# A change to a kernel

A Trainium2 kernel in raw Bass. Each change is traced through the code before it is run; then its result is given, and at the end why.

## The inputs

From the reference program:

~~~python
D_MODEL = 1024
BATCH = 1
SEQ = 256
DEPTH = 2
DEC_BATCH = 8
DEC_SEQ = 4
PAST_LEN = 1024
PAGE_SIZE = 128
N_A_LAYERS = DEPTH // 2
N_B_LAYERS = DEPTH - N_A_LAYERS
N_DENSE = (DEPTH + 1) // 2
N_MOE = DEPTH // 2
A_HEADS = 8
A_DQK = D_MODEL // (2 * A_HEADS)
A_DV = D_MODEL // A_HEADS
A_CHUNK = 64
GATE_CAP = 15.0
A_PROJ = A_HEADS * (2 * A_DQK + 2 * A_DV + 2)
B_HEADS = 8
Q_LORA = 384
KV_LORA = 256
NOPE_DIM = 128
ROPE_DIM = 64
B_DV = 128
ROPE_THETA = 10000.0
Q_BLOCK = 128
SOFTMAX_SCALE = (NOPE_DIM + ROPE_DIM) ** -0.5
D_FF = 2752
N_EXPERTS = 8
TOP_K = 2
D_FF_EXPERT = 3584
EPS = 1e-6
kernel_name = "yoco_mlstm_mla_moe_step"
~~~

The reference program's inputs, by name, type and shape:

~~~text
x_prompt: float32 [1, 256, 1024]
x_sample: float32 [8, 4, 1024]
state_C: float32 [1, 8, 8, 64, 128]
state_n: float32 [1, 8, 8, 64]
state_m: float32 [1, 8, 8]
cache_ckv: float32 [80, 128, 256]
cache_krope: float32 [80, 128, 64]
page_table: int32 [8, 8]
g_norm_a: float32 [1, 1024]
w_in_a: float32 [1, 1024, 3088]
b_gate_a: float32 [1, 16]
g_head_a: float32 [1, 8, 128]
w_out_a: float32 [1, 1024, 1024]
g_kv: float32 [1024]
w_dkv: float32 [1024, 320]
g_ckv: float32 [256]
w_uk: float32 [256, 8, 128]
w_uv: float32 [256, 8, 128]
g_norm_b: float32 [1, 1024]
w_dq: float32 [1, 1024, 384]
g_q: float32 [1, 384]
w_uq: float32 [1, 384, 1536]
w_o_b: float32 [1, 1024, 1024]
g_ffn_d: float32 [1, 1024]
w_gate_d: float32 [1, 1024, 2752]
w_up_d: float32 [1, 1024, 2752]
w_down_d: float32 [1, 2752, 1024]
g_ffn_m: float32 [1, 1024]
w_router: float32 [1, 1024, 8]
w_gate_m: float32 [1, 8, 1024, 3584]
w_up_m: float32 [1, 8, 1024, 3584]
w_down_m: float32 [1, 8, 3584, 1024]
g_final: float32 [1024]
~~~

## The kernel

This version passes the check below. Parts that the changes do not touch are left out, as marked.

~~~python
import math
from contextlib import ExitStack
import concourse.bass as bass
from concourse import mybir
F32 = mybir.dt.float32
I32 = mybir.dt.int32
U32 = mybir.dt.uint32
F32R = mybir.dt.float32r
P = 128
D = 1024
DC = D // P
TP = 256
NB, NS = 8, 4
TS = NB * NS
T = TP + TS
# ... lines 16 to 20 left out
NOPE, ROPE = 128, 64
CKV = 256
CT = CKV // P
# ... lines 24 to 26 left out
PAGE = 128
NPG = 8
PAST = NPG * PAGE
FF = 2752
FT = (FF + P - 1) // P
FLAST = FF - (FT - 1) * P
E = 8
FE = 3584
CW = 512
CE = FE // CW
KD = CW // P
SLOTS = 7
# ... lines 39 to 52 stand in the diff
G0, GROWS = {}, 0
for _name, _rows in GAINS:
    G0[_name] = GROWS
    GROWS += _rows
CONSTS = [("ident", P), ("ones", P), ("pmask", P), ("smask", (NB // 4) * TS), ("cos", T), ("sin", T),
          ("rot", ROPE), ("bsel", NB), ("eps", 1), ("one", 1)]
# ... lines 59 to 65 stand in the diff
    C0[_name] = (CCOLS, _cols)
    CCOLS += _cols
# ... lines 68 to 74 left out
def build(nc, i, out):
# ... lines 76 to 78 left out
    with ExitStack() as ctx:
        ctx.enter_context(nc.allow_non_contiguous_dma(reason="state vectors and gate biases: a few KiB in all"))
        def sb(name, shape, dt=F32):
            return ctx.enter_context(nc.sbuf_tensor(name, shape, dt))
        def sem(name):
# ... lines 84 to 91 stand in the diff
        cs = sb("cs", [P, CCOLS])
        gT = sb("gT", [P, GROWS])
        wg = sb("wg", [P, DC, 2 * H])
        cols = sb("cols", [P, 16])
        tiny = sb("tiny", [H, 32])
        ints = sb("ints", [1, 8], I32)
        pages = sb("pages", [1, NB * NPG], I32)
        with nc.sbuf_tensor("arena", [P, ARENA], F32) as arena:
# ... lines 100 to 109 stand in the diff
        def c(name, rows=P):
            a, n = C0[name]
            return cs[0:rows, a:a + n]
        def mc(name):
            a, n = M0[name]
            return arena[:, MAT + a:MAT + a + n]
        def gain(name, k):
            return gT[:, G0[name] + k:G0[name] + k + 1]
        def area(at, *dims, rows=P):
            n = 1
            for d in dims:
                n *= d
            v = arena[0:rows, at:at + n]
            if len(dims) == 2:
                return v.rearrange("p (a b) -> p a b", a=dims[0])
            if len(dims) == 3:
                return v.rearrange("p (a b d) -> p a b d", a=dims[0], b=dims[1])
            return v
        ident, ones = c("ident"), c("ones")
# ... lines 129 to 184 left out
        acc_sq = area(0, DC, T)
        def stdv(k):
# ... lines 187 to 198 stand in the diff
        rt = area(8192, 544)
        taken = [0]
# ... lines 201 to 205 left out
        lg, mk, pos, oh1, oh2, top, idf = (table(3, E) for _ in range(7))
        gk, cnt, fl, cum, nf, posI = table(3, 2), table(E), table(2 * E), table(2 * E), table(8), table(3, ITEMS + 1)
        sel, part16 = table(EXTRA, 2 * E), table(EXTRA, 2 * E)
        kb, pos2, rB, row, rsel = table(EXTRA), table(3, 2 * E), table(E), table(3, E), table(3, E)
        rowf = table(2, 3)
        wide48 = area(6144, 3, EXTRA, 2 * E)
        idx = sb("idx", [P, 1], U32)
        outrow = sb("outrow", [P, 2, 3], U32)
        idu = sb("idu", [P, 3, 8], U32)
        names = """ld_const ld_x ld_gain ld_tiny ld_wg ld_state ld_ac ld_pages ld_wr ld_gf
# ... lines 216 to 219 left out
            ckv_raw ckv_ready kr_ready cq_raw cq_ready ss2_full std2_ready sq2_ready
            uk_ready qn_ready rr_ready qr_ready rot_full ql_ready
# ... lines 222 to 228 stand in the diff
        ck_full = [sem(f"ck_full{b}") for b in range(NB)]
        cr_full = [sem(f"cr_full{b}") for b in range(NB)]
        w_full = [sem(f"w_full{k}") for k in range(SLOTS)]
        half_full = [sem(f"half_full{k}") for k in range(HALVES)]
# ... lines 233 to 268 left out
        CH = {name: n for n, (name, _) in enumerate(chunks)}
        slot_of = [0, 1, 4, 5, 2, 3, 6] + [n % 4 for n in range(CH["uq0"] + 1 - SLOTS)] + [4, 5, 6, 0]
        arrive, slot_sum, behind = [], [0] * SLOTS, []
        for n, (_, parts) in enumerate(chunks):
# ... lines 273 to 275 left out
        release = {}
# ... lines 277 to 284 left out
        FGU = len(FHALF)
# ... lines 286 to 294 left out
        def f_consumed(h):
            if h < FGU:
                last = min(2 * (h // 2) + 2, FT)
# ... lines 298 to 300 left out
        elsewhere = {"uv": rflat[:, 18688:18688 + 2 * H * DV], "wo0": rflat[:, 20736:20736 + SLOTW],
                     "wo1": arena[:, 13248:13248 + SLOTW]}
        def home(name):
# ... lines 304 to 316 stand in the diff
            return (half_full[place(h % IH)], it * (16 * IH // HALVES) + 16 * (h // HALVES + 1))
        NU = 2 * H
        def filler(u):
            return range(GB * CG * u // NU, GB * CG * (u + 1) // NU)
        def turned_by_a(n):
# ... lines 322 to 333 stand in the diff
            n_ga, n_gd = [0], [0]
            def arrived(name):
                pe.wait_ge(w_full[slot_of[CH[name]]], arrive[CH[name]])
# ... lines 337 to 358 left out
            def split_product(o, a, b, start, stop):
                pe.matmul(o, a[0], b[0], start=start, stop=False)
                pe.matmul(o, a[1], b[0], start=False, stop=False)
                return pe.matmul(o, a[0], b[1], start=False, stop=stop)
            def sum_squares(k, chunks_, sq, first):
                if k:
                    pe.wait_ge(S["std_ready"], k)
                for m in range(chunks_):
                    pe.wait_ge(S["sq_ready"], first + m + 1)
# ... lines 368 to 371 left out
            pe.transpose(bank[4][:, 0:GROWS], Dh[0][0:GROWS, 0:P], ident[0:GROWS, 0:GROWS]).then_inc(S["gt_full"], 1)
# ... lines 373 to 540 left out
            for h in range(FGU, len(FHALF)):
                pe.wait_ge(S["f_lo"], h + 1)
                w = [fview(wpart[:, h % STAGES, part, :], h) for part in range(2)]
                first = (h - FGU) % 2 == 0
# ... lines 545 to 632 left out
            def cache_group(n):
# ... lines 634 to 643 left out
                part, half = g // 2, g % 2
# ... lines 645 to 776 left out
            tri = mc("tri")
            for t0, tn, tt in TOK:
                ins = product(bank[4][:, 32 + tt * E:32 + (tt + 1) * E],
                              [(ones, mk[:, s, :]) for s in range(tt)] + [(tri, mk[:, tt, :])])
            ins = product(bank[4][:, 64:64 + E], [(ones, mk[:, s, :]) for s in range(3)])
# ... lines 782 to 862 stand in the diff
            def link(ins):
                chain[0] += 1
                ins.then_inc(S["dchain"], 1)
                v.wait_ge(S["dchain"], chain[0])
            def low(dst, src, high):
                return v.tensor_tensor(dst, src, high.bitcast(F32), ALU.subtract)
# ... lines 869 to 887 left out
            v.tensor_scalar(tiny[:, 2:4], tiny[:, 0:2], 1.0 / CAP, None, ALU.mult).then_inc(S["bg_ready"], 1)
# ... lines 889 to 904 left out
            def step(row, t):
# ... lines 906 to 925 left out
            v.tensor_scalar(rM, rM, -1.0, None, ALU.mult).then_inc(S["rows_ready"], 1)
# ... lines 927 to 962 left out
            def weights(h):
                v.wait_ge(S["exp_done"], h + 1)
                s, w = bank[2 + h % 2], Wt[h % 2]
                v.tensor_tensor(w[:, 0:TP + P], Dh[h % 2][:, 0:TP + P], s[:, 0:TP + P], ALU.mult)
                v.tensor_tensor(Ws[h % 4], Dh[h % 2][0:TS, TP + P:WM], s[0:TS, TP + P:WM],
                                ALU.mult).then_inc(S["W_made"], 1)
# ... lines 969 to 1030 left out
            def f_split(h):
                name, a0, w = FHALF[h]
                v.wait_ge(S["f_hi"], h + 1)
                dst, high = (fview(wpart[:, h % STAGES, part, :], h) for part in (1, 0))
# ... lines 1035 to 1126 left out
            def p_weights(u):
                keys = (units[u][1] + 1) * P
                p = prob2[u % 2][:, 0:keys]
                v.tensor_scalar(p, p, reciprocal_sum(u, P), None, ALU.mult).then_inc(S["p_ready"], 1)
# ... lines 1131 to 1146 left out
            def cache_evac(n):
                v.wait_ge(S["tp_full"], n + 1)
                j, part, half = n // CG % GB, n % CG // 2, n % 2
# ... lines 1150 to 1161 left out
            def s_out(g, rs):
                v.wait_ge(S["av_full"], g + 1)
                v.tensor_scalar(osb, bank[4][:, 0:CKV], rs, None, ALU.mult).then_inc(S["os_ready"], 1)
            def turned(g):
                v.wait_ge(S["ol_full"], NU + g + 1)
                v.tensor_copy(qls[:, :, g * GB:(g + 1) * GB, :].rearrange("p a b n -> p a (b n)"),
                              bank[2][:, 0:CT * P].rearrange("p (a n) -> p a n", a=CT)).then_inc(S["ol_ready"], 1)
# ... lines 1169 to 1181 left out
            s_weights(1)
            s_out(1, rs)
# ... lines 1184 to 1196 stand in the diff
                    for half in range(2):
                        o = in_d()
# ... lines 1199 to 1205 stand in the diff
                link(v.max(top[:, tt, :], lg[:, tt, :]))
                link(v.max_index(idu[:, tt, :], top[:, tt, :], lg[:, tt, :]))
# ... lines 1208 to 1212 left out
            v.tensor_tensor(mk, mk, mc("valid").unsqueeze(2).to_broadcast([P, 3, E]), ALU.mult).then_inc(S["mask_ready"], 1)
# ... lines 1214 to 1219 left out
            link(v.tensor_copy(posI[:, :, 0:E], pos))
            def one_hots(item):
                for tt in range(3):
# ... lines 1223 to 1231 stand in the diff
            slot_tokens(1)
            link(v.tensor_tensor_scan(cum, fl, mc("kbase"), 0.0, ALU.add, ALU.min))
# ... lines 1234 to 1237 left out
            link(v.tensor_tensor(sel, extras(cum), mc("jidx").rearrange("p (j x) -> p j x", j=EXTRA), ALU.is_equal))
            link(v.tensor_tensor(sel, sel, extras(fl), ALU.mult))
            link(v.tensor_tensor(part16, sel, extras(mc("eidx")), ALU.mult))
            link(v.reduce_sum(nf[:, 1:1 + EXTRA], part16, AX.X))
            v.tensor_copy(ints[0:1, 0:2 + EXTRA], nf[0:1, 0:2 + EXTRA]).then_inc(S["tables_ready"], 1)
            link(v.tensor_tensor(part16, sel, extras(mc("kbase")), ALU.mult))
            link(v.reduce_sum(kb, part16, AX.X))
            link(v.tensor_copy(pos2.rearrange("p a (e k) -> p a e k", k=2), pos.unsqueeze(3).to_broadcast([P, 3, E, 2])))
            link(v.tensor_tensor(wide48, pos2.unsqueeze(2).to_broadcast([P, 3, EXTRA, 2 * E]),
                                 sel.unsqueeze(1).to_broadcast([P, 3, EXTRA, 2 * E]), ALU.mult))
            link(v.reduce_sum(posI[:, :, E:E + EXTRA], wide48, AX.X))
            link(v.tensor_tensor(posI[:, :, E:E + EXTRA], posI[:, :, E:E + EXTRA], kb.unsqueeze(1).to_broadcast([P, 3, EXTRA]),
# ... lines 1250 to 1270 stand in the diff
            for k, oh in enumerate((oh1, oh2)):
                link(v.tensor_tensor(rsel, oh, row, ALU.mult))
# ... lines 1273 to 1299 stand in the diff
                    ins = v.scalar_tensor_tensor(out=acc[0:tn, tt, :], in0=expert_out[0:tn, k, tt, :], scalar=gk[0:tn, tt, k:k + 1],
                                                 in1=acc[0:tn, tt, :], op0=ALU.mult, op1=ALU.add)
# ... lines 1302 to 1304 left out
            for t0, tn, tt in TOK:
                v.wait_ge(S["fin_ss"], tt + 1)
                s = cols[0:tn, 8 + tt:9 + tt]
                link(v.reciprocal(s, s))
                v.scalar_tensor_tensor(out=acc[0:tn, tt, :], in0=acc[0:tn, tt, :], scalar=s, in1=gfin[0:tn, :],
                                       op0=ALU.mult, op1=ALU.mult).then_inc(S["fin_ready"], 1)
        @block.scalar
        def _(a):
# ... lines 1313 to 1318 left out
            def link(ins):
                n_link[0] += 1
                ins.then_inc(S["achain"], 1)
                a.wait_ge(S["achain"], n_link[0])
# ... lines 1323 to 1326 left out
            def high(dst, src):
                return a.activation(dst, src, ACT.Copy)
            def squares(chunks_, src, dst, sem_, first, m0=0):
                for m in range(m0, m0 + chunks_):
                    a.wait_ge(S[sem_], first + m + 1)
# ... lines 1332 to 1344 left out
            for m in range(HP):
                o = in_a()
                a.activation(qT[:, m, :], o[:, 0:T], ACT.Copy, scale=DK ** -0.5).then_inc(S["ga_free"], 1)
# ... lines 1348 to 1360 left out
            def gate_copy(m):
                a.wait_ge(S["og_full"], m + 1)
                a.activation(oT[:, m, :], bank[0][:, 0:T], ACT.Copy).then_inc(S["og_free"], 1)
# ... lines 1364 to 1417 left out
            for h in range(len(FHALF)):
# ... lines 1419 to 1427 left out
                if h % 2 and 3 <= h < FGU + 2:
                    for f in (h - 3, h - 2):
                        rows = P if f < FT - 1 else FLAST
                        a.wait_ge(S["gd_free"], GD_FFN + f + 1)
                        high(hp[0:rows, 0, f, :], sg[f % 3][0:rows, :]).then_inc(S["hp_hi"], 1)
# ... lines 1433 to 1442 left out
            for h in range(H):
# ... lines 1444 to 1447 left out
                a.activation(qn[h % 2], o[:, 0:T], ACT.Copy).then_inc(S["ga_free"], 1)
                o = in_a()
                a.activation(rtmp[h % 2], o[0:ROPE, 0:T], ACT.Copy).then_inc(S["ga_free"], 1)
# ... lines 1451 to 1458 left out
            def cache_evac(n):
                a.wait_ge(S["tp_full"], n + 1)
                j, part, half = n // CG % GB, n % CG // 2, n % 2
# ... lines 1462 to 1470 left out
            def s_weights(g):
                a.wait_ge(S["pt_full"], NU + 3 * g + 1)
                a.activation(PTs[:, 0:4 * P], bank[2][:, :], ACT.Copy).then_inc(S["pta_ready"], 1)
            def uv_evac(h):
                a.wait_ge(S["uv_full"], h + 1)
                a.activation(xn[:, h, 0:TP], bank[h % 2][:, 0:TP], ACT.Copy).then_inc(S["uv_free"], 1)
# ... lines 1477 to 1491 left out
            s_exp(1)
            for h in range(2, H):
# ... lines 1494 to 1539 stand in the diff
                link(a.activation(xtk[0:tn, tt, :], acc[0:tn, tt, :], ACT.Square, accum_out=s))
                a.activation(s, s, ACT.Sqrt, bias=c("eps", tn), scale=1.0 / D).then_inc(S["fin_ss"], 1)
        @block.gpsimd
        def _(g):
# ... lines 1544 to 1548 left out
                g.dma_start(Ce[r:r + DK, j, :, DV], st_n[:, h].rearrange("b k -> k b")).then_inc(S["ld_state"], 16)
            g.wait_ge(S["gates_full"], 1)
# ... lines 1551 to 1557 stand in the diff
                g.dma_start(out[2][0, 0].rearrange("(g a) k v -> a k g v", a=2)[par], Cp[rows, :, 0:DV]).then_inc(S["stored"], 16)
                g.dma_start(out[3][0, 0].rearrange("(g a) k -> a k g", a=2)[par], Cp[rows, :, DV]).then_inc(S["stored"], 16)
# ... lines 1560 to 1566 left out
            def load_rotary(b):
                with g.Fori(0, NPG) as j:
                    page = g.value_load(pages[0:1, bass.ds(j + b * NPG, 1)], min_val=0, max_val=i["cache_krope"].shape[0] - 1)
                    g.dma_start(crk[b][:, bass.ds(j, 1), :],
                                i["cache_krope"][bass.ds(page, 1), :, :].rearrange("g p c -> p g c")).then_inc(cr_full[b], 16)
            g.wait_ge(S["stored"], 16 * STORES_A)
            g.wait_ge(S["gd_full"], GD_FFN + FT)
            g.wait_ge(S["hp_lo"], FT)
# ... lines 1575 to 1580 left out
            g.wait_ge(*release[CH["uk"]])
            load_rotary(5)
            g.wait_ge(S["gd_free"], GD_QL)
            for n, (dst_c, dst_r) in enumerate(((out[5][0], out[6][0]), (out[10], out[11]))):
                for dst, a0, a1 in ((dst_c, 0, CKV), (dst_r, CKV, CKV + ROPE)):
                    if n == 0:
                        g.dma_start(dst.rearrange("(t p) c -> p t c", p=P), ctok[:, 0:2, a0:a1]).then_inc(S["kv_stored"], 16)
                    else:
                        g.dma_start(dst.rearrange("b s c -> (b s) c"), ctok[0:TS, 2, a0:a1]).then_inc(S["kv_stored"], 16)
            g.wait_ge(*release[CH["uq1"]])
# ... lines 1591 to 1594 left out
            g.dma_start(gfin, i["g_final"].rearrange("(a n) -> a n", a=1).to_broadcast([P, D])).then_inc(S["ld_gf"], 16)
            g.dma_start(arena[:, MAT:MAT + MCOLS], i["mconst"]).then_inc(S["ld_gf"], 16)
            g.wait_ge(S["kv_stored"], 64)
# ... lines 1598 to 1604 stand in the diff
            fetch_tokens(1)
            g.wait_ge(S["tables_ready"], 1)
            n_items = g.value_load(ints[0:1, 0:1], min_val=E, max_val=ITEMS)
# ... lines 1608 to 1614 stand in the diff
            for t0, tn, tt in TOK:
                for k in range(2):
                    g.indirect_dma_start(expert_out[0:tn, k, tt, :], None, ys[:, :],
                                         bass.IndirectOffsetOnAxis(ap=outrow[0:tn, k, tt:tt + 1], axis=0)).then_inc(out_full[tt], 16)
# ... lines 1619 to 1621 left out
        def _(sp):
            sp.dma_start(xtok[:, 0, :], i["x_prompt"][0, 0:P, :]).then_inc(S["ld_x"], 16)
            sp.dma_start(xtok[:, 1, :], i["x_prompt"][0, P:TP, :]).then_inc(S["ld_x"], 16)
            sp.dma_start(xtok[0:TS, 2, :], i["x_sample"].rearrange("b s d -> (b s) d")).then_inc(S["ld_x"], 16)
            sp.dma_start(cs[:, :], i["const"]).then_inc(S["ld_const"], 16)
            for name, rows in GAINS:
# ... lines 1628 to 1630 left out
                sp.dma_start(Dh[0][G0[name]:G0[name] + rows, 0:P], src).then_inc(S["ld_gain"], 16)
            def load_cache(b):
                with sp.Fori(0, NPG) as j:
                    page = sp.value_load(pages[0:1, bass.ds(j + b * NPG, 1)], min_val=0, max_val=i["cache_ckv"].shape[0] - 1)
                    sp.dma_start(ctk[b][:, bass.ds(j, 1), :],
                                 i["cache_ckv"][bass.ds(page, 1), :, :].rearrange("g p c -> p g c")).then_inc(ck_full[b], 16)
            for n, (name, parts) in enumerate(chunks):
                if name == "dd4":
                    sp.wait_ge(S["gd_full"], GD_FFN + FT)
                    sp.wait_ge(S["hp_lo"], FT)
                    sp.wait_ge(S["stored"], 16 * STORES_A)
                    sp.wait_ge(S["ld_pages"], 16)
                    load_cache(0)
                    load_cache(1)
                if name == "wo0":
                    for b in range(2, 5):
                        load_cache(b)
                    sp.wait_ge(*release[CH["uk"]])
                    load_cache(5)
                    sp.wait_ge(*release[CH["uq1"]])
                    load_cache(6)
                    sp.wait_ge(S["gd_full"], GD_QL + CT * H)
                    load_cache(7)
                if name in ("wo0", "wo1"):
                    sp.wait_ge(S["av_full"], 1)
                elif name in ("uq1", "uv"):
                    sp.wait_ge(S["gd_full"], GD_CKV)
                elif n >= SLOTS:
                    sp.wait_ge(*release[behind[n]])
                for k, w, at, rows, src in parts:
# ... lines 1661 to 1668 stand in the diff
                    src = w[bass.ds(e, 1), j * CW + half * CW // 2:j * CW + (half + 1) * CW // 2, :]
# ... lines 1670 to 1691 stand in the diff
                item_first(it, it + 1)
            item_rest(E - 1, E - 1)
            def expert(number):
# ... lines 1695 to 1707 stand in the diff
                sp.dma_start(dst, acc[0:tn, tt, :]).then_inc(S["outs"], 16)
            sp.wait_ge(S["outs"], 48)
            sp.wait_ge(S["stored"], 16 * STORES_A)
# ... lines 1711 to 1717 left out
def shape_constants():
# ... lines 1719 to 1722 left out
    parts = {
# ... lines 1724 to 1730 left out
    half = ROPE // 2
# ... lines 1732 to 1734 left out
    pos = np.concatenate([np.arange(TP), PAST + t % NS]).astype(f)
    inv = (f(10000.0) ** (-np.arange(half, dtype=f) / f(half))).astype(f)
    ang = (pos[:, None] * inv[None, :]).astype(f)
    for name, fn in (("cos", np.cos), ("sin", np.sin)):
        tab = fn(ang).astype(f).T
        parts[name] = np.concatenate([tab, tab, np.zeros((P - ROPE, T))])
# ... lines 1741 to 1749 stand in the diff
    tri = np.where(r[:, None] <= r[None, :], 0.0, NEG)
    own = np.full((P, TS), NEG)
# ... lines 1752 to 1778 left out
~~~

## The check

Each version is built for the chip and then run in the instruction-level simulator with its race detector on. The run must end, and the outputs must be finite and agree with the reference within bounds. A version can fail by a data race, a semaphore race, a deadlock, NaN or inf, wrong values, a read of memory that it has not written, or a refusal by the build. The simulator fills memory that was never written with NaN and refuses most reads of bytes that still belong to an earlier tile.

## Change 1, to the kernel above

~~~diff
--- before.py
+++ after.py
@@ -39,14 +39,17 @@
 SLOTW = DC * CW
 ARENA = 18368
 HALFW = SLOTW // 2
-HALVES = 7
+HALVES = 14
 STAGES = 3
-ORDER = [("gate", 0), ("up", 0)] + [(kind, j + (kind != "down")) for j in range(CE - 1) for kind in ("gate", "up", "down")]
-ORDER += [("down", CE - 1)]
-IH = 2 * len(ORDER)
+TCAP = 96
+STRIPS = TCAP // 32
+GATED = [[(kind, j, half) for half in range(2) for kind in ("gate", "up")] for j in range(CE)]
+DOWNS = [[("down", j, half) for half in range(2)] for j in range(CE)]
+ORDER = GATED[0] + sum((GATED[j + 1] + DOWNS[j] for j in range(CE - 1)), []) + DOWNS[CE - 1]
+IH = len(ORDER)
 EPS = 1e-6
 NEG = -1e30
-EXTRA = 4
+EXTRA = 5
 ITEMS = E + EXTRA
 GAINS = [("g_norm_a", DC), ("g_head_a", H), ("g_ffn_d", DC), ("g_kv", DC), ("g_norm_b", DC), ("g_ffn_m", DC),
          ("g_ckv", CT), ("g_q", QT)]
@@ -59,7 +62,7 @@
 GB = 4
 GROUPS = NB // GB
 CG = 6
-MCONSTS = [("tri", P), ("iota", P), ("eidx", 2 * E), ("kbase", 2 * E), ("jidx", 4 * 2 * E), ("ebase", E), ("xbase", E),
+MCONSTS = [("tri", P), ("iota", P), ("eidx", 2 * E), ("kbase", 2 * E), ("jidx", EXTRA * 2 * E), ("ebase", E), ("xbase", E),
            ("tok", 3), ("valid", 3)]
 C0, CCOLS = {}, 0
 for _name, _cols in CONSTS:
@@ -84,8 +87,9 @@
             return ctx.enter_context(nc.semaphore(name))
         with nc.sbuf_tensor("ring", [P, SLOTS, SLOTW], F32) as ring:
             pass
-        mring = sb("mring", [P, HALVES, HALFW])
-        sb("gap", [P, 4 * SLOTW - HALVES * HALFW])
+        with nc.sbuf_tensor("mring", [P, HALVES, HALFW], F32) as mring:
+            pass
+        sb("slots03", [P, 4 * SLOTW])
         wpart = sb("wpart", [P, STAGES, 2, HALFW], F32R)
         xT = sb("xT", [P, DC, T])
         xn = sb("xn", [P, DC, T])
@@ -100,10 +104,7 @@
             pass
         with nc.sbuf_tensor("ffparts", [P, 2 * (FT + DC) * T], F32R) as ffparts:
             pass
-        sb("below", [P, ARENA - 3 * D - 4 * CW])
-        ybuf = sb("ybuf", [P, D])
-        xgp = sb("xgp", [P, 2, D], F32R)
-        hhp = sb("hhp", [P, 2, 2, CW], F32R)
+        sb("below", [P, ARENA])
         bank = [ctx.enter_context(nc.psum_tensor(f"bank{n}", [P, 512], F32)) for n in range(5)]
         wide = ctx.enter_context(nc.psum_tensor("wide", [P, 3 * 512], F32))
         bank += [wide[:, 512 * n:512 * (n + 1)] for n in range(3)]
@@ -187,12 +188,15 @@
             return den if k == 0 else area(9600 if 2 <= k <= 4 else 6912, T)
         acc = area(0, 3, D)
         xtk = area(3072, 3, D)
-        xg = [xgp[:, part, :].rearrange("p (a b) -> p a b", a=DC) for part in range(2)]
+        ybuf = area(13248, D)
+        xg = area(14272, DC, TCAP)
+        hhT = [area(15040, KD, TCAP), area(15424, KD, TCAP)]
+        ub = [area(15808, CW), area(16320, CW)]
         hh = [area(7168, CW), area(7680, CW)]
         Pm = area(10240, 3, P)
         xgt = area(3072, D)
         xs = nc.dram_tensor("xs", [T, D], F32, kind="Internal").ap()
-        ys = nc.dram_tensor("ys", [ITEMS * P, D], F32, kind="Internal").ap()
+        ys = nc.dram_tensor("ys", [ITEMS * TCAP, D], F32, kind="Internal").ap()
         expert_out = mring[:, 3:6, :].rearrange("p h n -> p (h n)").rearrange("p (k t n) -> p k t n", k=2, t=3)
         gfin = area(9216, D)
         sl = [area(6144, CW), area(6656, CW)]
@@ -222,7 +226,7 @@
             sc_full max_ready p_exp p_ready pt_full pt_ready pta_ready ol_full ol_ready av_full os_ready tp_full tpa_free tpd_free
             uv_full uv_free uvs_full uvs_ready
             lg_full mask_ready rank_full tables_ready p_made
-            f_hi f_lo f_used xp_hi xp_lo hp_hi hp_lo hi_ready lo_ready used silu_done hh_hi xg_hi y_hi gu_done misc_full m_full xg_ready gk_exp fin_ss kv_stored misc_free y_free
+            f_hi f_lo f_used xp_hi xp_lo hp_hi hp_lo used silu_done y_hi gu_done u_summed turn_full turn_free slot_full tok_full xg_ready gk_exp fin_ss kv_stored y_free
             xs_stored idx_made xgt_full y_stored acc_ready
             dchain achain fin_sq fin_ready outs""".split()
         S = {n: sem(n) for n in names}
@@ -304,13 +308,6 @@
             return elsewhere.get(name, ring[:, slot_of[CH[name]], :])
         def wview(name, k, n):
             return home(name)[:, 0:k * n].rearrange("p (c n) -> p c n", c=k)
-        SHARED = CE + 1 + 2
-        def shared_at(it, use):
-            return it * SHARED + 3 + use + 1
-        def freed_at(it, use):
-            return it * (SHARED - 1) + 2 + use + 1
-        def turn_use(j):
-            return j if j == 0 else j + 1
         def place(h):
             return h % HALVES
         def loaded(it, h):
@@ -322,12 +319,8 @@
             return n + 1 if n < GB * CG else GB * CG + (n - GB * CG) // 2 + 1
         def turned_by_d(n):
             return (n - GB * CG - 1) // 2 + 1
-        def stage(h):
-            return h % STAGES
-        def turn_at(j):
-            return 2 * ORDER.index(("gate", j + 1)) + 1 if j < CE - 1 else 2 * ORDER.index(("down", j - 1)) + 1
-        def after(kind, j):
-            return STAGES + 2 * (ORDER.index((kind, j)) + 1)
+        def consumed(steps):
+            return ORDER.index(steps[-1]) + 1
         block = ctx.enter_context(nc.Block())
         @block.tensor
         def _(pe):
@@ -782,81 +775,73 @@
             ins.then_inc(S["rank_full"], 1)
             def slots():
                 for t0, tn, tt in TOK:
-                    ins = pe.matmul(bank[7][:, 0:1], Pm[0:tn, tt, :], mc("tok")[0:tn, tt:tt + 1], start=(tt == 0), stop=(tt == 2))
-                ins.then_inc(S["misc_full"], 1)
-            def tokens(half):
+                    ins = pe.matmul(bank[7][0:TCAP, CW - 1:CW], Pm[0:tn, tt, 0:TCAP], mc("tok")[0:tn, tt:tt + 1], start=(tt == 0), stop=(tt == 2))
+                ins.then_inc(S["slot_full"], 1)
+            def tokens():
+                for m in range(DC):
+                    ins = pe.transpose(bank[(7, 1)[m // 4]][:, m % 4 * TCAP:(m % 4 + 1) * TCAP],
+                                       xgt[0:TCAP, m * P:(m + 1) * P], ident[0:TCAP, 0:TCAP])
+                ins.then_inc(S["tok_full"], 1)
+            def strip(q):
+                return slice(32 * q, 32 * q + 32)
+            def twin_products(oX, oY, x, wA, wB, first, last):
+                for c in range(2):
+                    for q in range(STRIPS):
+                        pe.matmul(oX[strip(q), :], x[:, c, strip(q)], wA[c], start=(first and c == 0), stop=(last and c == 1))
+                    pe.matmul(oX[strip(3), :], x[:, c, strip(2)], wB[c], start=(first and c == 0), stop=(last and c == 1))
                 for q in range(4):
-                    m = half * 4 + q
-                    ins = pe.transpose(bank[6 + half][:, q * P:(q + 1) * P], xgt[:, m * P:(m + 1) * P], ident)
-                ins.then_inc(S["misc_full"], 1)
+                    ins = pe.matmul(oY[strip(q), :], x[:, q // 2, strip(q % 2)], wB[q // 2], start=first, stop=last)
+                return ins
             pe.wait_ge(S["p_made"], 1)
             slots()
+            pe.wait_ge(S["idx_made"], 1)
             pe.wait_ge(S["xgt_full"], 16)
-            tokens(0)
-            tokens(1)
+            tokens()
             pe.wait_ge(S["tables_ready"], 1)
             n_items = pe.value_load(ints[0:1, 0:1], min_val=E, max_val=ITEMS)
-            def free(it, use):
-                if use == 1:
-                    pe.wait_ge(S["xg_ready"], it + 1)
-                else:
-                    pe.wait_ge(S["misc_free"], freed_at(it, use - 2 + (use == 0)))
             with pe.Fori(0, n_items) as it:
-                def parts(h, a):
-                    pe.wait_ge(S["lo_ready"], it * IH + h + 1)
-                    return [wpart[:, stage(h), part, :].rearrange("p (c n) -> p c n", c=a) for part in range(2)]
-                def rows(kind, j, o, between=None):
-                    for half in range(2):
-                        if half and between:
-                            between()
-                        w = parts(2 * ORDER.index((kind, j)) + half, DC // 2)
-                        for q in range(DC // 2):
-                            m = half * DC // 2 + q
-                            ins = split_product(o, [x[:, m, :] for x in xg], [p[:, q, :] for p in w], m == 0, m == DC - 1)
-                        ins.then_inc(S["used"], 1)
-                def gate(j, between=None):
-                    pe.wait_ge(S["gu_done"], it * CE + 1 + max(0, j - 1))
-                    rows("gate", j, bank[j % 2][:, :], between)
-                def up(j, between=None):
-                    rows("up", j, bank[2 + j % 2][:, :], between)
+                def weights(step, chunks_):
+                    h = ORDER.index(step)
+                    pe.wait_ge(*loaded(it, h))
+                    return mring[:, place(h), :].rearrange("p (c n) -> p c n", c=chunks_)
+                def gate_up(j, half):
+                    if half == 0:
+                        pe.wait_ge(S["gu_done"], it * CE + 1 + max(0, j - 1))
+                    wg_, wu = (weights(step, DC // 2) for step in GATED[j][2 * half:2 * half + 2])
+                    for c in range(0, DC // 2, 2):
+                        m = half * DC // 2 + c
+                        ins = twin_products(bank[j % 2], bank[2 + j % 2], xg[:, m:m + 2, :], [wg_[:, c + n, :] for n in range(2)],
+                                            [wu[:, c + n, :] for n in range(2)], m == 0, m == DC - 2)
+                    ins.then_inc(S["used"], 2)
                 def turn(j):
                     pe.wait_ge(S["gu_done"], it * CE + 1 + j + 1)
-                    free(it, turn_use(j))
                     for q in range(KD):
-                        ins = pe.transpose(bank[6 + turn_use(j) % 2][:, q * P:(q + 1) * P], hh[j % 2][:, q * P:(q + 1) * P], ident)
-                    ins.then_inc(S["misc_full"], 1)
+                        ins = pe.transpose(bank[6 + j % 2][:, q * TCAP:(q + 1) * TCAP], hh[j % 2][0:TCAP, q * P:(q + 1) * P],
+                                           ident[0:TCAP, 0:TCAP])
+                    ins.then_inc(S["turn_full"], 1)
                 def down(j):
-                    pe.wait_ge(S["misc_free"], freed_at(it, turn_use(j)))
-                    for half in range(2):
-                        w = parts(2 * ORDER.index(("down", j)) + half, KD // 2)
-                        for q in range(KD // 2):
-                            m = half * KD // 2 + q
-                            for n in range(2):
-                                ins = split_product(bank[4 + n][:, :],
-                                                    [hhp[:, j % 2, part, m * P:(m + 1) * P] for part in range(2)],
-                                                    [p[:, q, n * CW:(n + 1) * CW] for p in w],
-                                                    j == 0 and m == 0, j == CE - 1 and m == KD - 1)
+                    pe.wait_ge(S["turn_free"], it * CE + j + 1)
+                    for half, step in enumerate(DOWNS[j]):
+                        w = weights(step, KD // 2)
+                        ins = twin_products(bank[4], bank[5], hhT[j % 2][:, 2 * half:2 * half + 2, :], [w[:, n, 0:CW] for n in range(2)],
+                                            [w[:, n, CW:D] for n in range(2)], j == 0 and half == 0, j == CE - 1 and half == 1)
                         ins.then_inc(S["used"], 1)
-                pe.wait_ge(S["misc_free"], freed_at(it, -1))
-                gate(0, lambda: pe.wait_ge(S["xg_ready"], it + 1))
-                up(0)
+                pe.wait_ge(S["xg_ready"], it + 1)
+                gate_up(0, 0)
+                gate_up(0, 1)
                 for j in range(CE - 1):
-                    gate(j + 1)
+                    gate_up(j + 1, 0)
                     turn(j)
-                    up(j + 1)
+                    gate_up(j + 1, 1)
                     if j == 0:
                         pe.wait_ge(S["p_made"], it + 2)
-                        free(it, 1)
                         slots()
                         pe.wait_ge(S["y_free"], it + 1)
                     down(j)
                 turn(CE - 1)
                 pe.wait_ge(S["xgt_full"], it * 16 + 32)
-                free(it, SHARED - 2)
-                tokens(0)
+                tokens()
                 down(CE - 1)
-                free(it, SHARED - 1)
-                tokens(1)
         @block.vector
         def _(v):
             chain = [0]
@@ -1184,13 +1169,8 @@
             turned(1)
             v.wait_ge(S["uvs_full"], 1)
             v.tensor_copy(xn[:, :, TP:T], bank[3][:, 0:H * TS].rearrange("p (h t) -> p h t", h=H)).then_inc(S["uvs_ready"], 1)
-            def split(it, h):
-                v.wait_ge(S["hi_ready"], it * IH + h + 1)
-                low(wpart[:, stage(h), 1, :], mring[:, place(h % IH), :], wpart[:, stage(h), 0, :]).then_inc(S["lo_ready"], 1)
             for m in range(DC):
                 add_residual(m)
-                if 4 <= m < 4 + STAGES:
-                    split(0, m - 4)
             normalise(5, DC, xT, "g_ffn_m", xn, "xn_ready")
             for dst in (xtk, acc):
                 for t0, tn, tt in TOK:
@@ -1199,7 +1179,7 @@
                         free_d(v.tensor_copy(dst[0:tn, tt, half * CW:(half + 1) * CW], o[0:tn, :]))
             v.wait_ge(S["lg_full"], 1)
             v.wait_ge(S["ld_gf"], 32)
-            link(v.memset(rt[:, 0:408], 0.0))
+            link(v.memset(rt[:, :], 0.0))
             link(v.tensor_copy(lg[:, 0:2, :], bank[4][:, 0:2 * E].rearrange("p (a b) -> p a b", a=2)))
             link(v.tensor_copy(lg[0:TS, 2, :], bank[4][0:TS, 2 * E:3 * E]))
             for tt in range(3):
@@ -1223,9 +1203,8 @@
                     ins = v.tensor_scalar(Pm[:, tt, :], mc("iota"), posI[:, tt, item], None, ALU.is_equal)
                 return ins
             def slot_tokens(full):
-                v.wait_ge(S["misc_full"], full)
-                v.tensor_scalar(idx[:, :], bank[7][:, 0:1], float(T - 1), None, ALU.min).then_inc(S["idx_made"], 1)
-                v.memset(cols[0:1, 15:16], 0.0).then_inc(S["misc_free"], 1)
+                v.wait_ge(S["slot_full"], full)
+                v.tensor_scalar(idx[0:TCAP, :], bank[7][0:TCAP, CW - 1:CW], float(T - 1), None, ALU.min).then_inc(S["idx_made"], 1)
             one_hots(slice(0, 1)).then_inc(S["p_made"], 1)
             pairs = lambda a: a.rearrange("p (e k) -> p e k", k=2)
             link(v.tensor_tensor(pairs(fl), cnt.unsqueeze(2).to_broadcast([P, E, 2]), pairs(mc("kbase")), ALU.is_gt))
@@ -1250,21 +1229,21 @@
                                  ALU.subtract))
             v.wait_ge(S["tables_ready"], 1)
             n_items = v.value_load(ints[0:1, 0:1], min_val=E, max_val=ITEMS)
-            def take_tokens(half, count):
-                v.wait_ge(S["xg_hi"], count)
-                cut = slice(half * CW, (half + 1) * CW)
-                low(xgp[:, 1, cut], bank[6 + half][:, :], xgp[:, 0, cut]).then_inc(S[("misc_free", "xg_ready")[half]], 1)
-            take_tokens(0, 1)
-            take_tokens(1, 2)
+            def take_tokens(count):
+                v.wait_ge(S["tok_full"], count)
+                for half in range(2):
+                    ins = v.tensor_copy(xg[:, half * DC // 2:(half + 1) * DC // 2, :],
+                                        bank[(7, 1)[half]][:, 0:4 * TCAP].rearrange("p (a b) -> p a b", a=4))
+                ins.then_inc(S["xg_ready"], 1)
             v.memset(cols[0:1, 12:13], 0.0).then_inc(S["gu_done"], 1)
-            v.memset(cols[0:1, 11:12], 0.0).then_inc(S["used"], STAGES)
             v.memset(cols[0:1, 13:14], 0.0).then_inc(S["y_free"], 1)
+            take_tokens(1)
             v.wait_ge(S["gk_exp"], 1)
             link(v.tensor_scalar(gk[:, :, 0:1], gk[:, :, 1:2], 1.0, None, ALU.add))
             link(v.reciprocal(gk[:, :, 0:1], gk[:, :, 0:1]))
             link(v.tensor_tensor(gk[:, :, 1:2], gk[:, :, 1:2], gk[:, :, 0:1], ALU.mult))
-            link(v.scalar_tensor_tensor(out=rB, in0=pairs(cum)[:, :, 0], scalar=float(P), in1=mc("xbase"), op0=ALU.mult, op1=ALU.add))
-            link(v.tensor_scalar(row, pos, float(P), None, ALU.is_ge))
+            link(v.scalar_tensor_tensor(out=rB, in0=pairs(cum)[:, :, 0], scalar=float(TCAP), in1=mc("xbase"), op0=ALU.mult, op1=ALU.add))
+            link(v.tensor_scalar(row, pos, float(TCAP), None, ALU.is_ge))
             link(v.tensor_tensor(row, row, rB.unsqueeze(1).to_broadcast([P, 3, E]), ALU.mult))
             link(v.tensor_tensor(row, row, pos, ALU.add))
             link(v.tensor_tensor(row, row, mc("ebase").unsqueeze(1).to_broadcast([P, 3, E]), ALU.add))
@@ -1273,27 +1252,26 @@
                 link(v.reduce_sum(rowf[:, k, :], rsel, AX.X))
             link(v.tensor_scalar(outrow[:, :, :], rowf, 0.0, None, ALU.max))
             with v.Fori(0, n_items) as it:
-                for h in range(STAGES, IH + STAGES):
-                    split(it, h)
-                    for j in range(CE):
-                        first = 2 * ORDER.index(("up", j))
-                        if h == first + 3:
-                            v.wait_ge(S["silu_done"], it * CE + j + 1)
-                            v.wait_ge(S["used"], it * IH + after("up", j))
-                            v.tensor_tensor(hh[j % 2], sl[j % 2], bank[2 + j % 2][:, :], ALU.mult).then_inc(S["gu_done"], 1)
-                        if h == min(turn_at(j) + 3, IH - 1):
-                            v.wait_ge(S["hh_hi"], it * CE + j + 1)
-                            low(hhp[:, j % 2, 1, :], bank[6 + turn_use(j) % 2][:, :], hhp[:, j % 2, 0, :]).then_inc(S["misc_free"], 1)
-                    if h == 6:
-                        one_hots(bass.ds(it + 1, 1)).then_inc(S["p_made"], 1)
-                    if h == 11:
-                        slot_tokens(shared_at(it, 1))
-                    if h == IH:
-                        take_tokens(0, it * 2 + 3)
-                    if h == IH + 1:
-                        v.wait_ge(S["y_hi"], it + 1)
-                        v.tensor_copy(ybuf[:, CW:D], bank[5][:, :]).then_inc(S["y_free"], 1)
-                        take_tokens(1, it * 2 + 4)
+                def hidden(j):
+                    u = ub[j % 2]
+                    v.wait_ge(S["silu_done"], it * CE + j + 1)
+                    v.tensor_tensor(u[0:64, :], u[0:64, :], bank[2 + j % 2][0:64, :], ALU.add).then_inc(S["u_summed"], 1)
+                    v.wait_ge(S["u_summed"], it * CE + j + 1)
+                    v.tensor_tensor(hh[j % 2][0:TCAP, :], sl[j % 2][0:TCAP, :], u[0:TCAP, :], ALU.mult).then_inc(S["gu_done"], 1)
+                def turned(j):
+                    v.wait_ge(S["turn_full"], it * CE + j + 1)
+                    v.tensor_copy(hhT[j % 2], bank[6 + j % 2][:, 0:KD * TCAP].rearrange("p (a b) -> p a b", a=KD)).then_inc(S["turn_free"], 1)
+                hidden(0)
+                one_hots(bass.ds(it + 1, 1)).then_inc(S["p_made"], 1)
+                for j in range(1, CE):
+                    turned(j - 1)
+                    if j == 1:
+                        slot_tokens(it + 2)
+                    hidden(j)
+                turned(CE - 1)
+                take_tokens(it + 2)
+                v.wait_ge(S["y_hi"], it + 1)
+                v.tensor_tensor(ybuf[0:64, CW:D], ybuf[0:64, CW:D], bank[5][0:64, :], ALU.add).then_inc(S["y_free"], 1)
             for t0, tn, tt in TOK:
                 v.wait_ge(out_full[tt], 32)
                 for k in range(2):
@@ -1494,46 +1472,26 @@
                 uv_evac(h)
             s_weights(1)
             squares(4, xT, acc_sq, "gd_free", GD_MOE - DC)
-            for name in ("uv", "wo0"):
-                a.wait_ge(*release[CH[name]])
-            for h in range(STAGES):
-                a.wait_ge(*loaded(0, h))
-                high(wpart[:, stage(h), 0, :], mring[:, place(h), :]).then_inc(S["hi_ready"], 1)
             squares(4, xT, acc_sq, "gd_free", GD_MOE - DC, 4)
             root(5, D)
             a.wait_ge(S["mask_ready"], 2)
             a.activation(gk[:, :, 1:2], gk[:, :, 1:2], ACT.Exp).then_inc(S["gk_exp"], 1)
-            def take_tokens(half, full, count):
-                a.wait_ge(S["misc_full"], full)
-                a.activation(xgp[:, 0, half * CW:(half + 1) * CW], bank[6 + half][:, :], ACT.Copy).then_inc(S["xg_hi"], 1)
-            def split(it, h):
-                a.wait_ge(*loaded(it, h))
-                a.wait_ge(S["used"], it * IH + h + 1)
-                a.activation(wpart[:, stage(h), 0, :], mring[:, place(h % IH), :], ACT.Copy).then_inc(S["hi_ready"], 1)
             a.wait_ge(S["kv_stored"], 64)
-            take_tokens(0, shared_at(0, -2), 1)
-            take_tokens(1, shared_at(0, -1), 2)
             a.wait_ge(S["tables_ready"], 1)
             n_items = a.value_load(ints[0:1, 0:1], min_val=E, max_val=ITEMS)
             with a.Fori(0, n_items) as it:
-                for h in range(STAGES, IH + STAGES):
-                    split(it, h)
-                    for j in range(CE):
-                        first = 2 * ORDER.index(("gate", j))
-                        if h == first + 3:
-                            a.wait_ge(S["used"], it * IH + after("gate", j))
-                            a.wait_ge(S["gu_done"], it * CE + 1 + max(0, j - 1))
-                            a.activation(sl[j % 2], bank[j % 2][:, :], ACT.Silu).then_inc(S["silu_done"], 1)
-                        if h == min(turn_at(j) + 3, IH - 1):
-                            a.wait_ge(S["misc_full"], shared_at(it, turn_use(j)))
-                            a.activation(hhp[:, j % 2, 0, :], bank[6 + turn_use(j) % 2][:, :], ACT.Copy).then_inc(S["hh_hi"], 1)
-                    if h == IH:
-                        take_tokens(0, shared_at(it, SHARED - 2), it * 2 + 3)
-                    if h == IH + 1:
-                        a.wait_ge(S["used"], it * IH + after("down", CE - 1))
-                        a.wait_ge(S["y_stored"], it * 16 + 16 * EXTRA)
-                        a.activation(ybuf[:, 0:CW], bank[4][:, :], ACT.Copy).then_inc(S["y_hi"], 1)
-                        take_tokens(1, shared_at(it, SHARED - 1), it * 2 + 4)
+                def open_gate(j):
+                    a.wait_ge(S["used"], it * IH + consumed(GATED[j]))
+                    a.activation(ub[j % 2][0:64, :], bank[2 + j % 2][64:P, :], ACT.Copy)
+                    a.activation(ub[j % 2][64:TCAP, :], bank[j % 2][TCAP:P, :], ACT.Copy)
+                    a.activation(sl[j % 2][0:TCAP, :], bank[j % 2][0:TCAP, :], ACT.Silu).then_inc(S["silu_done"], 1)
+                for j in range(CE):
+                    open_gate(j)
+                a.wait_ge(S["used"], it * IH + IH)
+                a.wait_ge(S["y_stored"], it * 16 + 16 * EXTRA)
+                a.activation(ybuf[0:64, CW:D], bank[5][64:P, :], ACT.Copy)
+                a.activation(ybuf[64:TCAP, CW:D], bank[4][TCAP:P, :], ACT.Copy)
+                a.activation(ybuf[0:TCAP, 0:CW], bank[4][0:TCAP, :], ACT.Copy).then_inc(S["y_hi"], 1)
             for t0, tn, tt in TOK:
                 a.wait_ge(S["acc_ready"], tt + 1)
                 s = cols[0:tn, 8 + tt:9 + tt]
@@ -1551,7 +1509,7 @@
             g.dma_start(wg[:, :, 0:E], rows_of(i["w_router"][0], 0, E)).then_inc(S["ld_wr"], 16)
             g.wait_ge(S["ld_const"], 16)
             for n in range(E, ITEMS):
-                g.dma_start(ys[n * P:(n + 1) * P, :], cs[:, 0:D]).then_inc(S["y_stored"], 16)
+                g.dma_start(ys[n * TCAP:(n + 1) * TCAP, :], cs[0:TCAP, 0:D]).then_inc(S["y_stored"], 16)
             g.wait_ge(S["st_free"], HP)
             for par in range(2):
                 rows = slice(par * DK, (par + 1) * DK)
@@ -1598,7 +1556,7 @@
             def fetch_tokens(count):
                 g.wait_ge(S["xs_stored"], 48)
                 g.wait_ge(S["idx_made"], count)
-                g.indirect_dma_start(xgt, None, xs[:, :], bass.IndirectOffsetOnAxis(ap=idx[:, 0:1], axis=0)).then_inc(S["xgt_full"], 16)
+                g.indirect_dma_start(xgt[0:TCAP, :], None, xs[:, :], bass.IndirectOffsetOnAxis(ap=idx[0:TCAP, 0:1], axis=0)).then_inc(S["xgt_full"], 16)
             for t0, tn, tt in TOK:
                 g.wait_ge(S["gd_free"], GD_MOE + 2 * tt + 2)
                 g.dma_start(xs[t0:t0 + tn, :], xtk[0:tn, tt, :]).then_inc(S["xs_stored"], 16)
@@ -1608,7 +1566,7 @@
             with g.Fori(2, n_items + 2) as it:
                 fetch_tokens(it)
                 g.wait_ge(S["y_free"], it)
-                g.dma_start(ys[bass.ds(it * P - 2 * P, P), :], ybuf[:, :]).then_inc(S["y_stored"], 16)
+                g.dma_start(ys[bass.ds(it * TCAP - 2 * TCAP, TCAP), :], ybuf[0:TCAP, :]).then_inc(S["y_stored"], 16)
             g.wait_ge(S["y_stored"], n_items * 16 + 16 * EXTRA)
             g.tensor_tensor(cols[32:33, 15:16], c("one", 1), c("one", 1), ALU.add)
             g.wait_ge(S["xs_stored"], 48)
@@ -1661,8 +1619,8 @@
                     dst = home(name)[0:rows, at:at + k * w].rearrange("p (c n) -> p c n", c=k)
                     sp.dma_start(dst, src).then_inc(w_full[slot_of[n]], 16)
             def expert_half(e, h):
-                kind, j = ORDER[h // 2]
-                w, a, half = i[f"w_{kind}_m"][0], HALFW // CW if kind != "down" else KD // 2, h % 2
+                kind, j, half = ORDER[h]
+                w, a = i[f"w_{kind}_m"][0], HALFW // CW if kind != "down" else KD // 2
                 if kind != "down":
                     src = w[bass.ds(e, 1), half * D // 2:(half + 1) * D // 2, j * CW:(j + 1) * CW]
                 else:
@@ -1670,22 +1628,22 @@
                 sp.dma_start(mring[:, place(h), :].rearrange("p (c n) -> p c n", c=a),
                              src.rearrange("e (c p) n -> p (e c) n", p=P)).then_inc(half_full[place(h)], 16)
             def item_rest(it, e):
-                h0 = 2 * ORDER.index(("down", 0))
                 for h in range(HALVES, IH):
-                    if h != h0:
-                        sp.wait_ge(S["lo_ready"], it * IH + h - HALVES + 1)
-                        expert_half(e, h)
-                    if h == h0 + 1:
-                        expert_half(e, h0)
-            def item_first(it, e, halves=range(HALVES)):
-                for h in halves:
-                    sp.wait_ge(S["lo_ready"], it * IH + IH + h - HALVES + 1)
+                    sp.wait_ge(S["used"], it * IH + h - HALVES + 1)
                     expert_half(e, h)
-            for h in range(HALVES):
-                if place(h) * HALFW < GB * (CT + 1) * PAST:
+            def item_first(it, e):
+                for h in range(HALVES):
+                    sp.wait_ge(S["used"], it * IH + IH + h - HALVES + 1)
+                    expert_half(e, h)
+            for h in [*range(9), 13, 9, 10, 11, 12]:
+                if h < 6:
                     sp.wait_ge(S["sc_full"], NU + GROUPS)
                 else:
                     sp.wait_ge(S["av_full"], GROUPS)
+                if h == 9:
+                    sp.wait_ge(*release[CH["uv"]])
+                if 10 <= h < 13:
+                    sp.wait_ge(*release[CH["wo0"]])
                 expert_half(0, h)
             with sp.Fori(0, E - 1) as it:
                 item_rest(it, it)
@@ -1695,13 +1653,11 @@
                 return sp.value_load(ints[0:1, number], min_val=0, max_val=E - 1)
             sp.wait_ge(S["tables_ready"], 1)
             n_items = sp.value_load(ints[0:1, 0:1], min_val=E, max_val=ITEMS)
-            item_first(E - 1, expert(slice(1, 2)), range(STAGES))
             with sp.If(n_items > E):
                 with sp.Fori(E, n_items) as it:
-                    e, following = expert(bass.ds(it - (E - 1), 1)), expert(bass.ds(it - (E - 2), 1))
-                    item_first(it - 1, e, range(STAGES, HALVES))
+                    e = expert(bass.ds(it - (E - 1), 1))
+                    item_first(it - 1, e)
                     item_rest(it, e)
-                    item_first(it, following, range(STAGES))
             for t0, tn, tt in TOK:
                 sp.wait_ge(S["fin_ready"], tt + 1)
                 dst = out[0][0, t0:t0 + tn, :] if tt < 2 else out[1].rearrange("b s d -> (b s) d")
@@ -1741,9 +1697,9 @@
     const = np.concatenate([parts[n] for n, _ in CONSTS], axis=1).astype(f)
     m = {
         "tri": np.where(r[:, None] <= r[None, :], 1.0, 0.0), "iota": np.tile(r, (P, 1)),
-        "eidx": np.tile(np.arange(2 * E) // 2, (P, 1)), "kbase": np.tile(P * (1 + np.arange(2 * E) % 2), (P, 1)),
-        "jidx": np.tile(np.repeat(np.arange(EXTRA), 2 * E), (P, 1)), "ebase": np.tile(P * np.arange(E), (P, 1)),
-        "xbase": np.tile(P * (E - 1 - np.arange(E)), (P, 1)), "tok": np.stack([r, r + P, r + TP], axis=1),
+        "eidx": np.tile(np.arange(2 * E) // 2, (P, 1)), "kbase": np.tile(TCAP * (1 + np.arange(2 * E) % 2), (P, 1)),
+        "jidx": np.tile(np.repeat(np.arange(EXTRA), 2 * E), (P, 1)), "ebase": np.tile(TCAP * np.arange(E), (P, 1)),
+        "xbase": np.tile(TCAP * (E - 1 - np.arange(E)), (P, 1)), "tok": np.stack([r, r + P, r + TP], axis=1),
         "valid": np.stack([np.ones(P), np.ones(P), r < TS], axis=1),
     }
     mconst = np.concatenate([m[n] for n, _ in MCONSTS], axis=1).astype(f)
~~~

### Trace

1. The hunks in order.
- Constants: HALVES 14, TCAP 96, STRIPS 3. ORDER lists (kind, j, half), so IH = 7*4 + 7*2 = 42. EXTRA 5, ITEMS 13.
- `jidx` is widened.
- `mring` becomes an overlay on the old ring. `slots03` holds 4*SLOTW.
- ybuf, xgp and hhp leave their own tensors, and `below` takes the whole ARENA.
- ybuf, xg, hhT and ub become arena views. `ys` has ITEMS*TCAP rows.
- Semaphores: seven names go and five come (u_summed, turn_full, turn_free, slot_full, tok_full). half_full grows to 14.
- The index helpers are replaced by `consumed`.
- PE: strip products in banks 0-5, turns in 6/7, tokens in 7 and 1, slots in bank 7 column 511.
- DVE: the splits go, the rt memset is full, and there are hidden, turned, slot_tokens and take_tokens.
- ACT: the splits go, open_gate comes, and the y evacuation has three copies.
- Pool: 96-row fetches and stores.
- SP: new gates for the first 14 halves, and a simpler tail.
- Host constants use TCAP.

2. Layout. mring is 14*2048 = 28672 words, exactly the ring's 7*4096. `slots03` (16384) plus wpart (3*2*2048 = 12288) cover the same words, so halves 8..13 lie on wpart. The MoE no longer uses wpart. `below` was 18368-3072-2048 = 13248 and the removed tensors held 5120, so the total is unchanged. Arena views: ybuf 13248..14272, xg to 15040, hhT to 15808, ub to 16832, inside 18368.

3. Tables in `rt` (544 words): 7*24 = 168, then 6+8+16+16+8+42 = 96, then 80+80, then 5+48+8+24+24 = 109, then 6. The sum is 539, which fits. nf uses entries 0..6 of 8, and ints 0..6 of 8. MCOLS grows by 16 to 390. MAT stands in left-out lines, so its upper neighbour cannot be checked.

4. Is EXTRA = 5 enough? There are 576 assignments and at most 288 per expert. A first extra needs 97 tokens, two extras need 193. Six extras need at least 3*193 = 579, above 576. One expert needs at most 288/96 = 3 items, which matches the two kbase values 96 and 192. Output row: `ebase + xbase + 96*cum + pos` = 96*(7+cum)+pos. With cum counted from 0, as `sel` compares it with jidx, pos 96 goes to item 8+cum and pos 192 to item 9+cum. The lines that bring cum to that base are left out and unchanged.

5. Products. `twin_products` puts gate for tokens 0..95 in oX rows 0..95, and up for tokens 64..95 in oX rows 96..127. oY rows 0..63 hold the even chunks of up for tokens 0..63, and rows 64..127 the odd chunks. ACT copies oY 64..127 to ub[0:64] and oX 96..127 to ub[64:96], and DVE adds oY 0..63. That is the full sum. Down uses the same arrangement: bank 4 rows 96..127 go to ybuf[64:96, CW:D], and bank 5's halves are summed.

6. Do start flags clear a neighbour? The Trainium skill's PSUM page makes the zero region bank × written quadrant. Each strip is one quadrant, and each group starts once: c == 0 at m == 0 for oX, `start=first` for oY. Turns clear only banks 6/7, and tokens only 7 and 1, while down accumulates in 4/5. The three slots() matmuls are consecutive. Starts at 0/32/64/96 are legal column tiles. The ACT copies of 32 rows from 96 to 64 and 64 rows from 64 to 0 stay on quadrant starts.

7. `used` counts. ORDER opens g0h0 u0h0 g0h1 u0h1, then GATED[1] at 4..7 and DOWNS[0] at 8,9. PE increments to 2, 4, 6, 8, 9, 10; the last down reaches 42. ACT's `consumed(GATED[0])` = 4 and GATED[1] gives 8. SP loads half 14 at `used` >= 1 and half 41 at 28. For the next item, half 0 waits 42-13 = 29, when step 28 in place 0 is consumed. The load threshold per place is it*48 + 16*(h//14+1), which fits three loads per item. The initial STAGES increment of `used` is removed together with its user.

8. Could the extra items hang? SP runs item_rest(7), then for it = 8..n_items-1 item_first(it-1) and item_rest(it). Nothing is prefetched past the end, so expert_out in halves 3..5 meets no late weight load. Its gathers follow y_stored for every item, after PE's last read.

9. Bank reuse. gate_up(2,0) waits gu_done it*7+2, so hidden(0) has finished with banks 0 and 2 and with ub[0]. gate_up(0,0) of the next item waits it*7+1, all of the previous item. turn(j) into bank 6+j%2 follows down(j-2), which waited turn_free. hh[j%2] is rewritten by hidden(j+2), after `used` for GATED[j+2], issued after turn(j); PE matmuls complete in order.

10. Bank 7 is shared by slots, turns and tokens: does DVE read column 511 while PE writes the bank? slot_tokens(it+2) precedes hidden(1), and turn(1) waits gu_done it*7+3, which is hidden(1). Before the loop PE has `pe.wait_ge(S["idx_made"], 1)`. slots() follows xg_ready it+1, which covers the token read of banks 7 and 1. The end tokens() follows turn_free for turn 5 and gu_done for all seven. Closed.

11. Bank 1 before the loop: tokens() writes it without a gu_done wait. It does follow p_made 1, which DVE gives after all its token copies and the logits. ACT's uv_evac and root precede normalise in that chain. Closed.

12. Pool and xgt. fetch_tokens(2) waits idx_made 2, which depends on slots() in item 0, after tokens() read xgt. Item 0 waits xgt_full 32. The store waits y_free 2, and ACT's next ybuf write waits y_stored it*16+80, with five initial stores = 80. DVE now writes xg without ACT's kv_stored gate, yet Pool waits `kv_stored` 64 before fetching, and xgt_full then tok_full carry that order. wide48 (6144..6384) is read by DVE before take_tokens(1), hence before ACT can write sl.

13. First loads. Half 9 is words 18432..20480 and half 10 is 20480..22528. uv sits at 18688..20736 and wo0 at 20736..24832. Half 9 waits release uv, and 10, 11, 12 wait uv and wo0; half 12 starts at 24576. Half 13 (26624..28672) touches neither and waits only `av_full`. Halves 7 and 8 likewise; uq1 in slot 4 precedes the attention. Formerly ACT and DVE wrote this region only after both releases, so half 13 is earlier than before. Part of what else lived there is in left-out lines.

14. DVE ordering: the add into u carries u_summed and is waited before the product, so the same-engine read is guarded. ACT's unmarked copies come before the marked Silu on a strict FIFO queue. PE, DVE and ACT orders agree per j: hidden(0), turn(0), turned(0), slots, slot_tokens, hidden(1). No cycle appears.

15. No fault is found. The riskiest new access is SP's load of mring halves over old ring contents, half 13 above all. For the printed tenants it closes by `sp.wait_ge(S["av_full"], GROUPS)` and the two release waits. The likeliest surprise is a hidden tenant of that region or of the words after MAT. The forecast is a pass.

Verdict before the run: it passes the check (chance of passing: 77 in 100).

### Result

The version passed the check. It also gave the right result on a Trainium2 chip.

## Why change 1 passed

A near version failed with a data race:

~~~text
RaceCondition: Single-core race (core 0)
READ(arena) without proper synchronization with prior op WRITE(arena) which is DVE instruction #654, but this READ is only synchronized with DVE instructions through #652.
Prior Instruction I-5423 : DVE TensorTensor wait:S[silu_done]>=R[DVE_tmp_5420] out=[dt.float32@arena_set+15808:[[18368, 64], [1, 512]]] in=[dt.float32@arena_set+15808:[[18368, 64], [1, 512]], dt.float32@bank2_set:[[512, 64], [1, 512]]] op=AluOpType.add  update:S[dchain]++1
[cut]
~~~

From that version to this one:

~~~diff
--- before.py
+++ after.py
@@ -227,5 +227,5 @@
             uv_full uv_free uvs_full uvs_ready
             lg_full mask_ready rank_full tables_ready p_made
-            f_hi f_lo f_used xp_hi xp_lo hp_hi hp_lo used silu_done y_hi gu_done turn_full turn_free slot_full tok_full xg_ready gk_exp fin_ss kv_stored y_free
+            f_hi f_lo f_used xp_hi xp_lo hp_hi hp_lo used silu_done y_hi gu_done u_summed turn_full turn_free slot_full tok_full xg_ready gk_exp fin_ss kv_stored y_free
             xs_stored idx_made xgt_full y_stored acc_ready
             dchain achain fin_sq fin_ready outs""".split()
@@ -1256,5 +1256,6 @@
                     u = ub[j % 2]
                     v.wait_ge(S["silu_done"], it * CE + j + 1)
-                    link(v.tensor_tensor(u[0:64, :], u[0:64, :], bank[2 + j % 2][0:64, :], ALU.add))
+                    v.tensor_tensor(u[0:64, :], u[0:64, :], bank[2 + j % 2][0:64, :], ALU.add).then_inc(S["u_summed"], 1)
+                    v.wait_ge(S["u_summed"], it * CE + j + 1)
                     v.tensor_tensor(hh[j % 2][0:TCAP, :], sl[j % 2][0:TCAP, :], u[0:TCAP, :], ALU.mult).then_inc(S["gu_done"], 1)
                 def turned(j):
~~~

The tightest new spot is in `hidden`: DVE adds into `u[0:64, :]` and its next instruction reads `u[0:TCAP, :]`. The Trainium skill's VectorE page says that DRAIN does not make such a same-engine read safe and that a semaphore does.

The near version used `link`, whose threshold is the Python number `chain[0]`, fixed when the code is traced. The `Fori` body is traced once but runs `n_items` times. On trip 0 the wait matches its own increment. From trip 1 on, `dchain` already stands at or above the constant, so the wait holds nothing.

The message fits. The prior write is the add to `arena` 15808, which is `ub[0]`, with `bank2` as input and `S[dchain]++`, so j is even. The reader was synchronised only through #652, not #654. The reader's own line is cut; it is likely the multiply into `hh[j % 2]`.

This version waits `S["u_summed"], it * CE + j + 1`. One increment per call and seven calls per item make that count exact on every trip. The rule on thresholds comes from the code; the message shows the missing order. In this version no printed `link` stands in the loop, and links outside it run once and stay valid; in the near version the links after the loop were weakened too, since `dchain` had run ahead of `chain[0]`.

The trace in hindsight. The forecast was right. Step 14 closed the deciding spot: the add "carries u_summed and is waited before the product". It did not evaluate `it * CE + j + 1` over the trips, nor note why `link` would fail inside the loop; step 15 ranked half 13 as riskier instead.

Steps 2 to 7 and 12 recount correctly: 539 words of tables, 390 constant columns, 42 steps, 80 from the first stores.

Left-out lines carried part of step 3 (what follows `MAT`), step 4 (the base of `cum`) and step 13 (other tenants, the slot of `uq1`). The pass settles these for the tested run in the simulator, and the chip result was right too.

To carry over. When a dependent pair of DVE instructions is put inside a `Fori`, check that the wait's threshold grows with the loop variable by the increments per trip; a helper that counts in Python while tracing orders only the first trip.
